# A change to a kernel

A Trainium2 kernel in raw Bass. Each change is traced through the code before it is run; then its result is given, and at the end why.

## The inputs

From the reference program:

~~~python
D_MODEL = 1024
BATCH = 1
SEQ = 512
DEPTH = 1
CHUNK = 64
Q_BLOCK = 128
FOX_HEADS = 8
FOX_HEAD_DIM = 64
FOX_WIDTH = FOX_HEADS * FOX_HEAD_DIM
GLA_HEADS = 4
GLA_KEY_DIM = 128
GLA_VAL_DIM = 256
GLA_QK_WIDTH = GLA_HEADS * GLA_KEY_DIM
GLA_V_WIDTH = GLA_HEADS * GLA_VAL_DIM
GLA_GATE_RANK = 16
GLA_GATE_TEMP = 16.0
GLA_NORM_EPS = 1e-5
PEER_HEADS = 8
PEER_N_KEYS = 128
PEER_N_EXPERTS = PEER_N_KEYS * PEER_N_KEYS
PEER_QUERY_DIM = 256
PEER_HALF = PEER_QUERY_DIM // 2
PEER_TOPK = 16
PEER_TOKEN_BLOCK = 128
ALPHA = (2.0 * DEPTH) ** 0.25
BETA = (8.0 * DEPTH) ** -0.25
LN_EPS = 1e-5
IN_SPLIT_SIZES = (FOX_WIDTH, FOX_WIDTH, FOX_WIDTH, FOX_HEADS,
                  GLA_QK_WIDTH, GLA_QK_WIDTH, GLA_V_WIDTH, GLA_V_WIDTH, GLA_GATE_RANK,
                  D_MODEL, D_MODEL)
IN_WIDTH = sum(IN_SPLIT_SIZES)
IN_SPLIT_POINTS = tuple(int(v) for v in np.cumsum(IN_SPLIT_SIZES)[:-1])
kernel_name = "hybrid_fox_gla_peer_block"
_drawn_inputs = setup_inputs
def setup_inputs(seed: int = 0) -> dict:
    key = jax.random.key(seed)
    ks = jax.random.split(key, 17)
    f32 = jnp.float32
    nrm = lambda k, shape: jax.random.normal(k, shape, f32)
    L = DEPTH
    return {
        "x": nrm(ks[0], (BATCH, SEQ, D_MODEL)),
        "w_in": nrm(ks[1], (L, D_MODEL, IN_WIDTH)) * D_MODEL ** -0.5,
        "fox_f_bias": 3.0 + 0.5 * nrm(ks[2], (L, FOX_HEADS)),
        "gla_gate_up": nrm(ks[3], (L, GLA_GATE_RANK, GLA_QK_WIDTH)) * GLA_GATE_RANK ** -0.5,
        "gla_gate_bias": 0.1 * nrm(ks[4], (L, GLA_QK_WIDTH)),
        "gla_norm_gain": 1.0 + 0.02 * nrm(ks[5], (L, GLA_HEADS, GLA_VAL_DIM)),
        "w_out_fox": nrm(ks[6], (L, FOX_WIDTH, D_MODEL)) * FOX_WIDTH ** -0.5,
        "w_out_gla": nrm(ks[7], (L, GLA_V_WIDTH, D_MODEL)) * GLA_V_WIDTH ** -0.5,
        "w_out": nrm(ks[8], (L, D_MODEL, D_MODEL)) * (D_MODEL ** -0.5 * BETA),
        "ln1_gain": 1.0 + 0.02 * nrm(ks[9], (L, D_MODEL)),
        "ln1_bias": 0.02 * nrm(ks[10], (L, D_MODEL)),
        "peer_w_query": nrm(ks[11], (L, D_MODEL, PEER_HEADS, PEER_QUERY_DIM)) * D_MODEL ** -0.5,
        "peer_sub_keys": nrm(ks[12], (L, PEER_HEADS, 2, PEER_N_KEYS, PEER_HALF)) * PEER_HALF ** -0.5,
        "peer_expert_u": nrm(ks[13], (L, PEER_N_EXPERTS, D_MODEL)) * D_MODEL ** -0.5,
        "peer_expert_v": nrm(ks[14], (L, PEER_N_EXPERTS, D_MODEL)) * BETA,
        "ln2_gain": 1.0 + 0.02 * nrm(ks[15], (L, D_MODEL)),
        "ln2_bias": 0.02 * nrm(ks[16], (L, D_MODEL)),
    }
def setup_inputs(seed=0):
    import zlib
    import numpy as np
    out = dict(_drawn_inputs(seed))
    spreads = {}
    factors = {'gla_norm_gain': 3.729, 'ln2_gain': 2.862, 'ln2_bias': 2.858}
    for name, (base, spread) in spreads.items():
        noise = np.random.default_rng([zlib.crc32(name.encode()), seed]).standard_normal(out[name].shape)
        drawn = base * np.exp(spread * noise) if base else spread * noise
        out[name] = __import__('jax').numpy.asarray(drawn.astype(out[name].dtype))
    for name, factor in factors.items():
        out[name] = (out[name] * factor).astype(out[name].dtype)
    return out
~~~

## The kernel

This version passes the check below. Parts that the changes do not touch are left out, as marked.

~~~python
from contextlib import ExitStack
import concourse.bass as bass
from concourse import mybir
ALU = mybir.AluOpType
ACT = mybir.ActivationFunctionType
AX = mybir.AxisListType
F32 = mybir.dt.float32
F32R = mybir.dt.float32r
BF16 = mybir.dt.bfloat16
U32 = mybir.dt.uint32
P = 128
D = 1024
S = 512
KC = D // P
TB = S // P
CHUNK = 64
NCH = S // CHUNK
FH, FD = 8, 64
GH, GK, GV = 4, 128, 256
# ... lines 20 to 37 left out
ND = S - P
# ... lines 39 to 59 left out
def build(nc, xT, x, mix_stream, fox_stream, small_w, fox_f_bias, gate_up, gate_bias, gla_gain,
          ln1_gain, ln1_bias, ln2_gain, ln2_bias, keysT, expert_uT, expert_v, out):
    gate_dram = nc.dram_tensor("gate_scratch", [NUNIT, P, NGB, UNIT * GB], F32, kind="Internal").ap()
    act_dram = nc.dram_tensor("activation_scratch", [NKEY, P, S], F32, kind="Internal").ap()
    with ExitStack() as ctx:
        origin = (nc.sbuf_base + 127) // 128 * 128
        ctx.enter_context(nc.sbuf_tensor("arena", [P, (411 * KIB // 2 + 128) // 4], F32))
        def at(name, shape, dt, kib):
            return nc.alloc_sbuf_tensor_at(name, shape, dt, offset=origin + int(kib * KIB))
# ... lines 69 to 71 left out
        x_hi = at("x_hi", [P, KC, S], F32R, 80)
        x_lo = at("x_lo", [P, KC, S], F32R, 96)
        Q = 112
        small_sb = at("small_sb", [P, KC, SMALL], F32, Q + 0)
        glrT = at("glrT", [GRANK + 1, S], F32, Q + 1.5)
        gate_up_sb = at("gate_up_sb", [GRANK + 1, GH * GK], F32, Q + 3.5)
        xT_raw = at("xT_raw", [P, KC, S], F32, Q + 48)
        f_hi = at("f_hi", [P, 4, S], F32R, Q + 0)
        f_lo = at("f_lo", [P, 4, S], F32R, Q + 8)
        fqT = at("fqT", [P, 4, S], F32, Q + 16)
        fkT = at("fkT", [P, 4, S], F32, Q + 24)
        fv = at("fv", [P, TB, 512], F32, Q + 32)
        kdec = at("kdec", [P, TB, 512], F32, Q + 40)
        gv = at("gv", [P, TB, D], F32, Q + 48)
        gqT = at("gqT", [P, GH, S], F32, Q + 64)
        la = at("la", [P, TB, 512], F32, Q + 72)
        probs = at("probs", [P, 4, S], F32, Q + 72)
        state = at("state", [P, 2, GH, GV], F32, Q + 16)
# ... lines 90 to 95 stand in the diff
        m_lo_parts = [at("m_lo_a", [P, 4, S], F32R, Q + 32), at("m_lo_b", [P, 4, S], F32R, Q + 80 + 3)]
        x1 = at("x1", [P, TB, D], F32, Q + 0)
        acc0 = at("acc0", [P, D], F32, Q + 16)
        ln_g1 = at("ln_g1", [P, D], F32, Q + 72)
        ln_b1 = at("ln_b1", [P, D], F32, Q + 76)
# ... lines 101 to 118 left out
        E = Q + 80
# ... lines 120 to 127 left out
        cum_hi = at("cum_hi", [FH, S], F32R, Q + 6)
        cum_lo = at("cum_lo", [FH, S], F32R, Q + 14)
        gla_gain_sb = at("gla_gain_sb", [P, D], F32, E + 3)
        cum = at("cum", [FH, S], F32, E + 7)
        logf = at("logf", [FH, S], F32, E + 9)
        logf2 = at("logf2", [FH, S], F32, E + 11)
        zero_row = at("zero_row", [FH, S], F32, Q + 72)
        tmp = at("tmp", [P, 2, S], F32, E + 9)
        pT = at("pT", [P, 2, S], F32, E + 9)
# ... lines 137 to 148 left out
        act_out = [at("act_out_a", [P, S], F32, Q + 56), at("act_out_b", [P, S], F32, Q + 58)]
# ... lines 150 to 152 left out
        etot = tiny[:, 80:112].rearrange("p (h c) -> p h c", h=GH)
# ... lines 154 to 159 left out
        sd = tiny[:, 220:224]
        f_bias = tiny[0:FH, 224:225]
        g0 = tiny[:, 64:64 + NPICK]
        token = tiny[:, 226:227]
        gsum = tiny[:, 232:240]
# ... lines 165 to 171 stand in the diff
        hi_done, split_done, quarter_used = sem("hi_done"), sem("split_done"), sem("quarter_used")
        const_made, pool_step = sem("const_made"), sem("pool_step")
        xt_in = [sem(f"xt_in{i}") for i in range(4)]
        small_in, gate_up_in, bias_in, gla_gain_in, gain_in = sem("small_in"), sem("gate_up_in"), sem("bias_in"), sem("gla_gain_in"), sem("gain_in")
        xt_hi, xt_split = sem("xt_hi"), sem("xt_split")
        sel_ready = sem("sel_ready")
# ... lines 178 to 184 stand in the diff
        rms_sqrt, silu_ready, o_gated = sem("rms_sqrt"), sem("silu_ready"), sem("o_gated")
        wout_done = sem("wout_done")
        oT_done, oT_hi, oT_split = sem("oT_done"), sem("oT_hi"), sem("oT_split")
        sig_ready, merged, m_hi_done, m_split = sem("sig_ready"), sem("merged"), sem("m_hi_done"), sem("m_split")
        x_in, ln_var, ln_sqrt, x1_ready, acc_ready = sem("x_in"), sem("ln_var"), sem("ln_sqrt"), sem("x1_ready"), sem("acc_ready")
        x1T_done, x1T_hi, x1T_split = sem("x1T_done"), sem("x1T_hi"), sem("x1T_split")
        q_evac, keys_in = sem("q_evac"), sem("keys_in")
        sc_done, sc_evac = sem("sc_done"), sem("sc_evac")
        best_ready, gate_exp, picks_ready, picks_turned = sem("best_ready"), sem("gate_exp"), sem("picks_ready"), sem("picks_turned")
        picks_evac, parts_ready, eidx_ready = sem("picks_evac"), sem("parts_ready"), sem("eidx_ready")
        gathered = [sem(f"gathered{i}") for i in range(GATHER)]
        act_got = [sem(f"act_got{i}") for i in range(NPICK // CHUNK_PICKS)]
        picked, value_split = sem("picked"), sem("value_split")
        oh_made, oh_ready, gm_done, gm_evac = sem("oh_made"), sem("oh_ready"), sem("gm_done"), sem("gm_evac")
        gm_written = [sem("gm_written_a"), sem("gm_written_b")]
        act_written = [sem("act_written_a"), sem("act_written_b")]
        gates_in = [sem("gates_in_a"), sem("gates_in_b")]
        act_in = [sem("act_in_a"), sem("act_in_b")]
        gelu_done, wt_mul, wt_hi_done, wt_done = sem("gelu_done"), sem("wt_mul"), sem("wt_hi_done"), sem("wt_done")
        ffn_done = sem("ffn_done")
        ln2_in, ln2_var, ln2_sqrt, y_ready, y_out = sem("ln2_in"), sem("ln2_var"), sem("ln2_sqrt"), sem("y_ready"), sem("y_out")
        act_step, dve_step = sem("act_step"), sem("dve_step")
        n_proj = 9 * 4
        first_merge = n_proj
        first_wout = first_merge + 4 * KC
        first_query = first_wout + 8
        first_expert = first_query + HP
        first_value = first_expert + NKEY
# ... lines 213 to 219 stand in the diff
            used = 0
            for h in range(halves):
                name, r = FILL[h // 2]
                if name == "gq":
                    used += h % 2
# ... lines 225 to 230 stand in the diff
            else:
                by_column = name in ("fq", "fk", "gq")
                eng.wait_ge(quarter_used, 4 * STREAMED.index(name) + (r + 1 if by_column else 4))
        def wait_split(eng, n):
            tile = n - first_expert
            if on_vector(tile):
                eng.wait_ge(value_split, sum(on_vector(k) for k in range(tile + 1)))
            else:
                eng.wait_ge(split_done, n + 1 - sum(on_vector(k) for k in range(tile + 1)))
        block = ctx.enter_context(nc.Block())
        @block.sync
        def _(sp):
# ... lines 243 to 251 left out
            for n in range(first_expert):
# ... lines 253 to 255 left out
                if first_merge <= n < first_wout and (n - first_merge) % 4 == 3:
                    load(n, fox_stream[(n - first_merge) // 4], 512)
# ... lines 258 to 269 left out
        def _(pool):
# ... lines 271 to 283 left out
            step(nc.gpsimd.affine_select(out=ident[:], in_=ident[:], compare_op=ALU.not_equal, fill=1.0, base=0,
                                         pattern=[[-1, P]], channel_multiplier=1))
            step(nc.gpsimd.affine_select(out=ident_b[:], in_=ident_b[:], compare_op=ALU.not_equal, fill=1.0, base=0,
                                         pattern=[[-1, P]], channel_multiplier=1))
            step(nc.gpsimd.affine_select(out=mask_b[:], in_=mask_b[:], compare_op=ALU.is_ge, fill=NEG, base=0,
                                         pattern=[[-1, P]], channel_multiplier=1))
            step(nc.gpsimd.affine_select(out=later[:], in_=later[:], compare_op=ALU.is_ge, fill=0.0, base=-1,
                                         pattern=[[-1, P]], channel_multiplier=1))
            step(nc.gpsimd.memset(later[CHUNK:P, 0:CHUNK], 0.0))
            step(nc.gpsimd.memset(chunk_ind[0:CHUNK, 0:1], 1.0))
            step(nc.gpsimd.memset(chunk_ind[CHUNK:P, 1:2], 1.0))
            step(nc.gpsimd.affine_select(out=head_sel_raw[:], in_=head_sel_raw[:], compare_op=ALU.not_equal, fill=-1.0, base=0,
# ... lines 296 to 304 left out
            for n in range(first_expert):
                fox = first_merge <= n < first_wout and (n - first_merge) % 4 == 3
                split_low(n, n % RING, 512 if fox else QW)
            acts = act_dram.rearrange("i j (t o) -> (i j t) o", o=1)
            rows = expert_v.rearrange("e p c -> (e p) c")
# ... lines 310 to 313 left out
            def gather_row(k):
                if k >= GATHER:
                    pool.wait_ge(picked, k - GATHER + 1)
                nc.gpsimd.indirect_dma_start(out=gat[:, k % GATHER, :], out_offset=None, in_=rows,
# ... lines 318 to 338 left out
        def _(pe):
            mm, tr = nc.tensor.matmul, nc.tensor.transpose
            def mm3(dst, l_hi, l_lo, r_hi, r_lo, first, last):
                mm(dst, l_lo, r_hi, start=first, stop=False)
                mm(dst, l_hi, r_lo, start=False, stop=False)
                return mm(dst, l_hi, r_hi, start=False, stop=last)
            quarter = [0]
            def columns(dst, a_hi, a_lo, kc=KC):
                n = quarter[0]
                pe.wait_ge(split_done, n + 1)
                s = n % RING
                for k in range(kc):
                    c = slice(k * P, (k + 1) * P)
                    ins = mm3(dst, w_hi[:, s, c], w_lo[:, s, c], a_hi[:, k, :], a_lo[:, k, :], k == 0, k == kc - 1)
                quarter[0] += 1
                return ins.then_inc(quarter_used, 1)
            def rows(dsts, a_hi, a_lo):
                for q in range(4):
                    n = quarter[0]
                    pe.wait_ge(split_done, n + 1)
                    s = n % RING
                    for kk in range(2):
                        k = 2 * q + kk
                        c = slice(kk * 512, kk * 512 + 512)
                        for t in range(TB):
                            r = slice(t * P, (t + 1) * P)
                            ins = mm3(dsts[t][:], a_hi[:, k, r], a_lo[:, k, r], w_hi[:, s, c], w_lo[:, s, c],
                                      k == 0, k == KC - 1)
                    ins.then_inc(quarter_used, 1)
                    quarter[0] += 1
                return ins
            pe.wait_ge(small_in, 16)
            for k in range(KC):
                if k % 2 == 0:
                    pe.wait_ge(xt_in[k // 2], 16)
                ins = mm(bank[7][0:SMALL, :], small_sb[:, k, :], xT_raw[:, k, :], start=(k == 0), stop=(k == KC - 1))
            ins.then_inc(small_done, 1)
            for u, name in enumerate(PT_UNITS):
                b = bank[4 * (u % 2):4 * (u % 2) + 4]
                if u == 0:
                    pe.wait_ge(xt_split, KC)
# ... lines 380 to 384 left out
                if name in ("fq", "fk", "gq"):
                    for c in range(4):
                        columns(b[c][:], x_hi, x_lo)
                elif name == "z":
                    pe.wait_ge(gate_up_in, 32)
                    for t in range(TB):
                        mm(b[t][:], glrT[:, t * P:(t + 1) * P], gate_up_sb[:], start=True, stop=True).then_inc(aux_done, 1)
                elif name == "sfx":
                    pe.wait_ge(la_ready, TB)
                    pe.wait_ge(const_made, 1)
                    for t in range(TB):
                        mm(b[t][:], later[:], la[:, t, :], start=True, stop=True).then_inc(aux_done, 1)
                elif name == "tot":
                    for h in range(GH):
                        for t in range(TB):
                            ins = mm(b[h][:, 2 * t:2 * t + 2], la[:, t, h * GK:(h + 1) * GK], chunk_ind,
                                     start=True, stop=True)
                        ins.then_inc(aux_done, 1)
# ... lines 403 to 421 stand in the diff
                            pe.wait_ge(split_done, n + 1)
                        c = slice(k * P, (k + 1) * P)
                        ins = mm3(dst[:], w_hi[:, n % RING, c], w_lo[:, n % RING, c], x_hi[:, k, :], x_lo[:, k, :],
                                  k == 0, k == KC - 1)
                        if k == KC - 1:
                            ins.then_inc(quarter_used, 1)
                    else:
                        n = 4 * STREAMED.index(name) + k // 2
                        if r == 0 and k % 2 == 0:
                            pe.wait_ge(split_done, n + 1)
                        c, t = slice(k % 2 * 512, k % 2 * 512 + 512), slice(r * P, (r + 1) * P)
                        ins = mm3(dst[:], x_hi[:, k, t], x_lo[:, k, t], w_hi[:, n % RING, c], w_lo[:, n % RING, c],
# ... lines 434 to 442 stand in the diff
                    pe.wait_ge(sel_ready, 1)
                if i < NS:
                    h, qb = divmod(i, TB)
                    p0, c = place(h)
                    w = (qb + 1) * P
# ... lines 448 to 450 left out
                    mm(L[:, 0:w], fqT[p0:p0 + 64, c, qb * P:w], fkT[p0:p0 + 64, c, 0:w], start=True, stop=False)
                    mm(L[:, qb * P:w], ident_b[:], mask_b[:], start=False, stop=False)
                    mm(L[:, 0:w], head_sel[:, h, :], cum_lo[:, 0:w], start=False, stop=False)
                    mm(L[:, 0:w], head_sel[:, h, :], cum_hi[:, 0:w], start=False, stop=True).then_inc(fox_logits, 1)
                if 3 <= i < NS + 3:
# ... lines 456 to 463 left out
                if i >= 4:
                    s = i - 4
                    h, qb = divmod(s, TB)
                    p0, c = place(h)
                    pe.wait_ge(fox_pT, s + 1)
                    if h % 2 == 0 and qb == 0 and c >= 2:
                        pe.wait_ge(fox_split, c - 1)
                    for kb in range(qb + 1):
# ... lines 472 to 479 stand in the diff
                if c == 1:
# ... lines 481 to 490 stand in the diff
                        t, p0 = r // 2, CHUNK * (r % 2)
# ... lines 492 to 502 stand in the diff
                for t in range(TB):
                    ins = tr(bank[v][:, t * P:(t + 1) * P], o[:, t, v * P:(v + 1) * P], ident[:])
                ins.then_inc(oT_done, 1)
            for d in range(KC):
                b = bank[4 * (d % 2):4 * (d % 2) + 4]
# ... lines 508 to 511 left out
                columns(b[0][:], x_hi, x_lo)
                columns(b[1][:], x_hi, x_lo)
                if d == 0:
                    pe.wait_ge(oT_split, KC)
# ... lines 516 to 524 left out
            pe.wait_ge(merged, KC - 1)
            for t in range(TB):
                r = slice(t * P, (t + 1) * P)
                for half in range(2):
                    for k in range(KC):
# ... lines 530 to 534 left out
                        ins = mm3(bank[2 * t + half][:], m_hi[:, k, r], m_lo_parts[k // 4][:, k % 4, r],
                                  w_hi[:, n % RING, c], w_lo[:, n % RING, c], k == 0, k == KC - 1)
                        if t == TB - 1 and k % 2 == 1:
                            ins.then_inc(quarter_used, 1)
                        elif k == KC - 1:
# ... lines 540 to 543 left out
            quarter[0] += 8
            pe.wait_ge(x1T_split, 2 * TB)
            for c in range(HP):
                if c >= 4:
                    pe.wait_ge(q_evac, c - 3)
                columns(bank[4 + c % 4][:], x_hi, x_lo)
            pe.wait_ge(q_evac, HP)
            pe.wait_ge(keys_in, 16)
            def key_scores(t):
                for g in range(4):
                    if t >= 1:
                        pe.wait_ge(sc_evac, 4 * (t - 1) + g + 1)
                    for j in range(4):
                        hp = 4 * g + j
                        ins = mm(bank[4 + g][:, j * P:(j + 1) * P], qT[:, t, hp, :], keys[:, hp, :],
                                 start=True, stop=True)
                    ins.then_inc(sc_done, 1)
            def score_tile(tile):
# ... lines 562 to 566 left out
                for c in range(KC):
                    w = slice(c * P, (c + 1) * P)
                    ins = mm3(bank[tile % 2][:], w_hi[:, s, w], w_lo[:, s, w], x_hi[:, c, :], x_lo[:, c, :],
                              c == 0, c == KC - 1)
                ins.then_inc(quarter_used, 1)
# ... lines 572 to 579 left out
            def gate_group(g):
# ... lines 581 to 583 left out
                for j in range(GT):
                    dst = bank[4 + g % 4][:, j * P:(j + 1) * P]
                    for part in (2, 1, 0):
                        ins = mm(dst, oh_j[:, g % 2, j // 2, :, j % 2], oh_gate[:, g % 2, part, j // 2, :, j % 2],
# ... lines 588 to 606 left out
            for v in range(NKEY - TAIL_TILES):
# ... lines 608 to 612 left out
                ins.then_inc(quarter_used, 1)
# ... lines 614 to 622 left out
        def _(sc):
# ... lines 624 to 630 left out
            def round_quarter(n, slot, width, land, free):
                sc.wait_ge(landed[slot % STAGE], land)
                if free is not None:
                    sc.wait_ge(quarter_used, free)
                act_f(w_hi[:, slot, 0:width], stage[:, slot % STAGE, 0:width], ACT.Copy).then_inc(hi_done, 1)
            def ahead(n):
                for m in range(next_hi[0], n + 1):
                    fox = first_merge <= m < first_wout and (m - first_merge) % 4 == 3
                    round_quarter(m, m % RING, 512 if fox else QW, 16 * (m // STAGE + 1),
                                  m - RING + 1 if m >= RING else None)
                next_hi[0] = max(next_hi[0], n + 1)
# ... lines 642 to 645 left out
            for k in range(KC):
                if k % 2 == 0:
                    sc.wait_ge(xt_in[k // 2], 16)
                if k == 4:
                    ahead(0)
                act_f(x_hi[:, k, :], xT_raw[:, k, :], ACT.Copy).then_inc(xt_hi, 1)
            ahead(3)
            sc.wait_ge(const_made, 1)
            sc.wait_ge(small_done, 1)
            act_f(glrT[0:GRANK, :], bank[7][32:32 + GRANK, :], ACT.Copy).then_inc(glr_ready, 1)
# ... lines 656 to 658 left out
            step(act_f(logf2[:], logf2[:], ACT.Exp, scale=-1.0))
            act_f(logf2[:], logf2[:], ACT.Ln, bias=1.0).then_inc(ff_ready, 1)
            act_f(head_sel[:], head_sel_raw[:], ACT.Copy).then_inc(sel_ready, 1)
            for u, name in enumerate(PT_UNITS):
                for r in range(4):
                    b = bank[4 * (u % 2) + r]
                    seen = 4 * sum(x not in AUX for x in PT_UNITS[:u])
                    ahead(seen + 5 + (r if name in ("fq", "fk") else 0 if name in AUX else 3))
                    wait_product(sc, name, r)
                    if name == "fq":
                        if r == 0:
                            sc.wait_ge(xt_split, KC)
                        act_f(fqT[:, r, :], b[:], ACT.Copy, scale=FD ** -0.5).then_inc(proj_evac, 1)
                    elif name == "fk":
                        act_f(fkT[:, r, :], b[:], ACT.Copy).then_inc(proj_evac, 1)
                    elif name == "fv":
                        act_f(fv[:, r, :], b[:], ACT.Copy).then_inc(proj_evac, 1)
                    elif name == "z":
# ... lines 677 to 680 left out
                        step(act_f(la[:, r, :], b[:], ACT.Copy))
                        step(act_f(tmp[:, r % 2, :], la[:, r, :], ACT.Abs))
                        step(act_f(tmp[:, r % 2, :], tmp[:, r % 2, :], ACT.Exp, scale=-1.0))
                        act_f(tmp[:, r % 2, :], tmp[:, r % 2, :], ACT.Ln, bias=1.0).then_inc(proj_evac, 1)
                    elif name == "sfx":
                        if r == 0:
                            sc.wait_ge(la_ready, TB)
                        act_f(kdec[:, r, :], b[:], ACT.Exp, scale=1.0 / GATE_TEMP).then_inc(proj_evac, 1)
                    elif name == "tot":
                        act_f(etot[:, r, :], b[:, 0:NCH], ACT.Exp, scale=1.0 / GATE_TEMP).then_inc(proj_evac, 1)
# ... lines 691 to 705 stand in the diff
                    sc.wait_ge(fox_max, i + 1)
                    if i >= 4:
                        sc.wait_ge(fox_turned, i - 3)
                    act_f(probs[:, i % 4, 0:w], fox_bank[i % 2][:, 0:w], ACT.Exp, bias=negmax[:, i:i + 1],
                          accum_out=psums[:, i:i + 1]).then_inc(fox_exp, 1)
                if 3 <= i < NS + 3:
                    s = i - 3
                    w = (s % TB + 1) * P
                    sc.wait_ge(fox_turned, s + 1)
# ... lines 715 to 734 stand in the diff
                                    accum_out=ss[:, 4 * t + 2 * half + j:4 * t + 2 * half + j + 1])
# ... lines 736 to 747 stand in the diff
            def round_merged(d):
                sc.wait_ge(merged, d + 1)
                act_f(m_hi[:, d, :], sig_b[:, d % 2, :], ACT.Copy).then_inc(m_hi_done, 1)
            for d in range(KC):
                b = bank[4 * (d % 2):4 * (d % 2) + 4]
                if d >= 2:
                    sc.wait_ge(merged, d - 1)
                ahead(first_merge + 4 * d + 5)
                sc.wait_ge(quarter_used, first_merge + 4 * d + 1)
# ... lines 757 to 759 left out
                ahead(first_merge + 4 * d + 7)
                if d >= 2:
                    sc.wait_ge(m_split, d - 1)
                sc.wait_ge(quarter_used, first_merge + 4 * d + 2)
                act_f(sig_b[:, d % 2, :], b[1][:], ACT.Sigmoid).then_inc(sig_ready, 1)
            sc.wait_ge(quarter_used, first_wout)
            sc.dma_start(x1[:], x.rearrange("(t p) d -> p t d", p=P)).then_inc(x_in, 16)
            ahead(first_wout + 7)
            round_merged(KC - 1)
            sc.dma_start(keys[:], keysT).then_inc(keys_in, 16)
            sc.wait_ge(m_split, KC)
            sc.dma_start(ln_g1[:], ln1_gain.broadcast_to([P, D])).then_inc(gain_in, 16)
            sc.dma_start(ln_b1[:], ln1_bias.broadcast_to([P, D])).then_inc(gain_in, 16)
            def round_x1(t):
                for half in range(2):
                    sc.wait_ge(x1T_done, 2 * t + half + 1)
                    act_f(x_hi[:, 4 * half:4 * half + 4, t * P:(t + 1) * P],
                          bank[2 * t + half][:].rearrange("p (k t) -> p k t", k=4), ACT.Copy).then_inc(x1T_hi, 1)
# ... lines 778 to 782 left out
            ahead(first_query + 1)
            round_x1(TB - 1)
            for c in range(HP):
                ahead(first_query + c + 5)
                sc.wait_ge(quarter_used, first_query + c + 1)
                act_f(qT[:, :, c, :], bank[4 + c % 4][:].rearrange("p (t n) -> p t n", t=TB), ACT.Copy).then_inc(q_evac, 1)
                if c == 0:
                    act_f(acc0[:], x1[:, 0, :], ACT.Copy, scale=ALPHA).then_inc(acc_ready, 1)
            for t in range(TB):
                for g in range(4):
                    sc.wait_ge(sc_done, 4 * t + g + 1)
                    act_f(score[t][:, 4 * g:4 * g + 4, :],
                          bank[4 + g][:].rearrange("p (a n) -> p a n", a=4), ACT.Copy).then_inc(sc_evac, 1)
# ... lines 796 to 798 left out
            def evac_picks(t):
                r = slice((t - 1) * P, t * P)
                sc.wait_ge(picks_turned, t)
                act_f(pick_keys[:, :, r], bank[2][:, 0:2 * P].rearrange("p (a t) -> p a t", a=2), ACT.Copy)
                act_f(gate_parts[:, 0, r], bank[2][:, 2 * P:3 * P], ACT.Copy).then_inc(picks_evac, 1)
            def gelu_tile(t):
                sc.wait_ge(quarter_used, first_expert + t + 1)
# ... lines 806 to 811 left out
            def evac_group(g):
# ... lines 813 to 816 left out
                act_f(gstage[b % 2][:, :, GT * j:GT * j + GT],
                      bank[4 + g % 4][:].rearrange("p (t i) -> p i t", t=GT), ACT.Copy).then_inc(gm_evac, 1)
# ... lines 819 to 822 left out
            def load_unit(u):
# ... lines 824 to 827 left out
                sc.dma_start(act[:, u % 2], act_dram[UNIT * u:UNIT * u + UNIT, :, P:S].rearrange("c p t -> p c t")
                             ).then_inc(act_in[u % 2], 16)
            def round_weight(v):
                sc.wait_ge(wt_mul, v + 1)
                if v >= WT:
                    sc.wait_ge(quarter_used, first_value + v - WT + 1)
                act_f(wt_hi[:, v % WT, :], act[:, v // UNIT % 2, v % UNIT, :], ACT.Copy).then_inc(wt_hi_done, 1)
            last_group_tile = FIRST_GATE + GATE_SPAN - 1
            for t in range(NKEY):
# ... lines 837 to 841 left out
                ahead(first_expert + t + 4)
# ... lines 843 to 855 left out
            for v in range(1, NKEY):
                round_weight(v)
                if v + 3 < NKEY:
                    ahead(first_value + v + 3)
# ... lines 860 to 871 left out
        def _(dve):
# ... lines 873 to 878 left out
            for k in range(KC):
                dve.wait_ge(xt_hi, k + 1)
                v.tensor_tensor(x_lo[:, k, :], xT_raw[:, k, :], x_hi[:, k, :], ALU.subtract).then_inc(xt_split, 1)
# ... lines 882 to 887 left out
            for r in range(TB):
                dve.wait_ge(proj_evac, 8 + r + 1)
                v.scalar_tensor_tensor(out=la[:, r, :], in0=la[:, r, :], scalar=0.0, in1=tmp[:, r % 2, :],
                                       op0=ALU.min, op1=ALU.subtract).then_inc(la_ready, 1)
            NS = FH * TB
            for i in range(NS + 5):
                if i < NS:
# ... lines 895 to 905 stand in the diff
                    dve.wait_ge(fox_exp, s + 1)
                    step(v.reciprocal(recips[:, s:s + 1], psums[:, s:s + 1]))
                    v.tensor_scalar(probs[:, s % 4, 0:w], probs[:, s % 4, 0:w], recips[:, s:s + 1], None,
                                    ALU.mult).then_inc(fox_norm, 1)
                if i >= 5 and (i - 5) % 8 == 7:
                    c = (i - 5) // 8
                    dve.wait_ge(fox_hi, c + 1)
# ... lines 913 to 927 stand in the diff
            dve.wait_ge(gla_gain_in, 16)
            for t in range(TB):
                for h in range(GH):
                    c = slice(h * GV, (h + 1) * GV)
                    ins = v.scalar_tensor_tensor(out=o[:, t, c], in0=o[:, t, c], scalar=rs[:, 4 * t + h:4 * t + h + 1],
# ... lines 933 to 942 stand in the diff
            def split_merged(d):
                dve.wait_ge(m_hi_done, d + 1)
                v.tensor_tensor(m_lo_parts[d // 4][:, d % 4, :], sig_b[:, d % 2, :], m_hi[:, d, :],
                                ALU.subtract).then_inc(m_split, 1)
            for d in range(KC):
                b = bank[4 * (d % 2):4 * (d % 2) + 4]
                dve.wait_ge(sig_ready, 2 * d + 2)
                dve.wait_ge(quarter_used, first_merge + 4 * d + 4)
                v.tensor_tensor(sig_a[:, d % 2, :], sig_a[:, d % 2, :], b[3][:], ALU.mult)
                step(v.tensor_tensor(sig_b[:, d % 2, :], sig_b[:, d % 2, :], b[2][:], ALU.mult))
# ... lines 953 to 955 left out
            split_merged(KC - 1)
# ... lines 957 to 961 left out
            def norm_apply(src, t, gain, bias, var, sqrt, done):
                dve.wait_ge(var, t + 1)
                v.scalar_tensor_tensor(out=src, in0=src, scalar=mv[:, t, 0:1], in1=gain[:],
                                       op0=ALU.subtract, op1=ALU.mult)
                dve.wait_ge(sqrt, t + 1)
                step(v.reciprocal(sd[:, t:t + 1], sd[:, t:t + 1]))
                v.scalar_tensor_tensor(out=src, in0=src, scalar=sd[:, t:t + 1], in1=bias[:],
                                       op0=ALU.mult, op1=ALU.add).then_inc(done, 1)
            def split_x1(t):
                for half in range(2):
                    dve.wait_ge(x1T_hi, 2 * t + half + 1)
                    k = slice(4 * half, 4 * half + 4)
                    v.tensor_tensor(x_lo[:, k, t * P:(t + 1) * P], bank[2 * t + half][:].rearrange("p (k t) -> p k t", k=4),
                                    x_hi[:, k, t * P:(t + 1) * P], ALU.subtract).then_inc(x1T_split, 1)
            dve.wait_ge(x_in, 16)
            dve.wait_ge(gain_in, 32)
            for t in range(TB):
                for half in range(2):
                    if t < TB - 1:
                        dve.wait_ge(wout_done, 2 * t + half + 1)
                    else:
                        dve.wait_ge(quarter_used, first_wout + 4 * half + 4)
                    c = slice(half * 512, half * 512 + 512)
                    ins = v.scalar_tensor_tensor(out=x1[:, t, c], in0=x1[:, t, c], scalar=ALPHA, in1=bank[2 * t + half][:],
                                                 op0=ALU.mult, op1=ALU.add)
# ... lines 987 to 994 left out
            def add_pick(k):
# ... lines 996 to 998 left out
                v.scalar_tensor_tensor(out=acc0[:], in0=gat[:, k % GATHER, :], scalar=weight[:, k:k + 1], in1=acc0[:],
                                       op0=ALU.mult, op1=ALU.add).then_inc(picked, 1)
            def weigh_picks(c):
                r = slice(c * CHUNK_PICKS, (c + 1) * CHUNK_PICKS)
                dve.wait_ge(act_got[c], 16 * CHUNK_PICKS)
                step(v.tensor_tensor(weight[:, r], weight[:, r], g0[:, r], ALU.mult))
# ... lines 1005 to 1034 left out
            def decode(t):
# ... lines 1036 to 1040 left out
                for a in range(2):
# ... lines 1042 to 1044 left out
                    ins = v.tensor_tensor(eq, eq, ti[:, :, a, :].unsqueeze(2).broadcast_to(square), ALU.mult)
# ... lines 1046 to 1048 left out
            def finish_gates(t):
# ... lines 1050 to 1054 left out
                if t == 0:
                    step(v.tensor_tensor(g0.rearrange("p (h k) -> p h k", h=PH), gx, share, ALU.mult))
                else:
                    v.tensor_tensor(gx, gx, share, ALU.mult).then_inc(picks_ready, 1)
# ... lines 1059 to 1067 left out
            step(v.scalar_tensor_tensor(out=spare[:], in0=ijg[:, 0, 0, :], scalar=float(NKEY), in1=ijg[:, 0, 1, :],
                                        op0=ALU.mult, op1=ALU.add))
            v.tensor_copy(eidx[:], spare[:])
            step(v.tensor_scalar(spare[:], spare[:], float(S), None, ALU.mult))
# ... lines 1072 to 1086 left out
            def one_hots(g):
# ... lines 1088 to 1093 left out
                for part in range(3):
                    ins = v.tensor_tensor(oh_gate[:, g % 2, part], oh_i[:, g % 2],
                                          by_pair(gate_parts[:, part, tok]), ALU.mult)
# ... lines 1097 to 1101 left out
            def weigh(w):
# ... lines 1103 to 1107 left out
                v.tensor_tensor(a, a, gates[:, u % 2, :, k, :], ALU.mult).then_inc(wt_mul, 1)
# ... lines 1109 to 1139 left out
            for t in range(1, TB):
                for half in range(2):
                    c = slice(half * 512, half * 512 + 512)
                    dve.wait_ge(ffn_done, 2 * (t - 1) + half + 1)
                    ins = v.scalar_tensor_tensor(out=x1[:, t, c], in0=x1[:, t, c], scalar=ALPHA, in1=bank[2 * t + half][:],
                                                 op0=ALU.mult, op1=ALU.add)
# ... lines 1146 to 1148 left out
def kernel(**inputs):
# ... lines 1150 to 1156 left out
    widths = [512, 512, 512, FH, GH * GK, GH * GK, D, D, GRANK, D, D]
    at = [sum(widths[:i]) for i in range(len(widths))]
    fq, fk, fv, ff, gq, gk, gv, gg, glr, mga, mgb = [w_in[:, a:a + n] for a, n in zip(at, widths)]
# ... lines 1160 to 1162 left out
    def rows(w, half, q):
        return w[2 * P * q:2 * P * (q + 1), 512 * half:512 * half + 512].reshape(2, P, 512).transpose(1, 0, 2).reshape(P, 1024)
    quarters = [columns(fq, c) for c in range(4)] + [columns(fk, c) for c in range(4)]
    quarters += [rows(fv, 0, q) for q in range(4)] + [rows(gk, 0, q) for q in range(4)]
    quarters += [columns(gq, c) for c in range(4)]
    quarters += [rows(w, half, q) for w in (gv, gg) for half in range(2) for q in range(4)]
    w_gla, w_fox, w_out = of("w_out_gla"), of("w_out_fox"), of("w_out")
    for d in range(D // P):
        quarters += [columns(mga, d), columns(mgb, d), columns(w_gla, d)]
    quarters += [rows(w_out, half, q) for half in range(2) for q in range(4)]
    w_query = of("peer_w_query").reshape(D, HP * P)
    quarters += [columns(w_query, c) for c in range(HP)]
    arrays = {
        "xT": x.reshape(S, KC, P).transpose(2, 1, 0),
        "x": x.reshape(S, D),
        "mix_stream": np.stack(quarters),
        "fox_stream": np.stack([columns(w_fox, d) for d in range(D // P)]),
        "small_w": np.concatenate([ff, ff, ff, ff, glr], axis=1).reshape(KC, P, SMALL).transpose(1, 0, 2),
# ... lines 1181 to 1187 left out
        "expert_uT": of("peer_expert_u").reshape(NKEY, NKEY, KC, P).transpose(0, 3, 2, 1).reshape(NKEY, P, D),
# ... lines 1189 to 1194 left out
    out = nc.dram_tensor("out_0", (S, D), F32, kind="ExternalOutput").ap()
    build(nc, out=out, **args)
    r = run_bass_kernel_spmd(nc, [{f"in_{k}": a for k, a in arrays.items()}], core_ids=[0])
    return r.results[0]["out_0"].reshape(1, S, D)
~~~

## The check

Each version is built for the chip and then run in the instruction-level simulator with its race detector on. The run must end, and the outputs must be finite and agree with the reference within bounds. A version can fail by a data race, a semaphore race, a deadlock, NaN or inf, wrong values, a read of memory that it has not written, or a refusal by the build. The simulator fills memory that was never written with NaN and refuses most reads of bytes that still belong to an earlier tile. The race detector takes semaphore waits and drains, with what follows from them, as order. Queue order serves between TensorE's matmuls and transposes, except in the row-tile case below; on another engine it does not order a compute instruction's write after an earlier compute instruction's read, whatever the distance. It also counts as data races, when nothing orders them, two engines on one PSUM bank and 32-partition quadrant, reads included; two matmuls from different row tiles of one tiling mode into one bank and quadrant; and two Pool instructions in which different Q7 cores both read or both write the same 16 partitions, the cores being counted from each operand's start partition. A wait on an engine's compute instruction covers its earlier compute instructions. Most reads of SBUF or PSUM bytes last written under another tensor's name are refused, padding included.

## Change 1, to the kernel above

~~~diff
--- before.py
+++ after.py
@@ -90,6 +90,7 @@
         o = at("o", [P, TB, D], F32, Q + 24)
         o_hi = at("o_hi", [P, KC, S], F32R, Q + 40)
         o_lo = at("o_lo", [P, KC, S], F32R, Q + 56)
+        silu_a = at("silu_a", [P, TB, S], F32, Q + 72)
         sig_a = at("sig_a", [P, 2, S], F32, Q + 72)
         sig_b = at("sig_b", [P, 2, S], F32, Q + 76)
         m_hi = at("m_hi", [P, KC, S], F32R, Q + 16)
@@ -165,7 +166,8 @@
         grec = tiny[:, 240:248]
         bank = [ctx.enter_context(nc.psum_tensor(f"bank{i}", [P, 512], F32)) for i in range(8)]
         fox_bank = [bank[0], bank[1]]
-        fill_bank = [bank[2], bank[7]]
+        fill_bank = [bank[2 if p % 2 == 0 else 7] for p in range(5 * TB)] + [bank[4], bank[5], bank[7], bank[6]]
+        o_bank = [[bank[4], bank[5]], [bank[6], bank[3]]]
         def sem(name):
             return ctx.enter_context(nc.semaphore(name))
         landed = [sem(f"landed{i}") for i in range(STAGE)]
@@ -178,7 +180,7 @@
         small_done, glr_ready, ff_ready, cum_ready = sem("small_done"), sem("glr_ready"), sem("ff_ready"), sem("cum_ready")
         aux_done, proj_evac = sem("aux_done"), sem("proj_evac")
         la_ready, kdec_ready = sem("la_ready"), sem("kdec_ready")
-        fill_evac = sem("fill_evac")
+        fill_done, fill_evac = sem("fill_done"), sem("fill_evac")
         fox_logits, fox_max, fox_exp, fox_norm = sem("fox_logits"), sem("fox_max"), sem("fox_exp"), sem("fox_norm")
         fox_turned, fox_pT, fox_pv, fox_hi, fox_split = sem("fox_turned"), sem("fox_pT"), sem("fox_pv"), sem("fox_hi"), sem("fox_split")
         kv_done, state_done, o_read, o_evac = sem("kv_done"), sem("state_done"), sem("o_read"), sem("o_evac")
@@ -213,7 +215,8 @@
         PT_UNITS = ["fq", "fk", "z", "fv", "sfx", "tot"]
         AUX = ["z", "sfx", "tot"]
         FILL = [("gk", r) for r in range(TB)] + [("gq", r) for r in range(TB)]
-        FILL += [("gv0", r) for r in range(TB)] + [("gv1", r) for r in range(TB)]
+        FILL += [(name, r) for name in ("gv0", "gv1", "gg0", "gg1") for r in range(TB)]
+        FILL_LAG = 2
         STREAMED = ["fq", "fk", "fv", "gk", "gq", "gv0", "gv1", "gg0", "gg1"]
         first_fill = 4 * STREAMED.index("gk")
         def fill_quarters_used(halves):
@@ -225,6 +228,14 @@
                 elif r == TB - 1:
                     used += 2
             return used
+        def wait_fill(eng, p):
+            name, r = FILL[p]
+            if name == "gq":
+                eng.wait_ge(quarter_used, first_fill + 4 + r + 1)
+            elif r == TB - 1:
+                eng.wait_ge(quarter_used, 4 * STREAMED.index(name) + 4)
+            else:
+                eng.wait_ge(fill_done, sum(q != "gq" and rr < TB - 1 for q, rr in FILL[:p + 1]))
         def wait_product(eng, name, r):
             if name in AUX:
                 eng.wait_ge(aux_done, 4 * AUX.index(name) + r + 1)
@@ -403,19 +414,24 @@
                 else:
                     rows(b, x_hi, x_lo)
             NS = FH * TB
-            assert len(FILL) * 2 == NS
+            assert 8 * TB == NS
             pe.wait_ge(proj_evac, 4 * PT_UNITS.index("sfx") + 3)
             def place(h):
                 return 64 * (h % 2), h // 2
-            def fill(i):
+            def fill(i, quarters=range(4)):
                 p, half = divmod(i, 2)
                 name, r = FILL[p]
-                dst = fill_bank[p % 2]
-                if half == 0 and 2 <= p < 2 + TB:
+                dst = fill_bank[p]
+                opens = half == 0 and quarters[0] == 0
+                if opens and 2 <= p < 2 + TB:
                     pe.wait_ge(kdec_ready, p - 1)
-                elif half == 0 and p >= 2 + TB:
+                elif opens and 2 + TB <= p < 5 * TB:
                     pe.wait_ge(fill_evac, p - 1 - TB)
-                for k in range(4 * half, 4 * half + 4):
+                elif opens and p == 5 * TB + 2:
+                    pe.wait_ge(fill_evac, 4 * TB)
+                elif opens and p >= 5 * TB:
+                    pe.wait_ge(o_evac, TB if p == 5 * TB + 3 else TB - 1)
+                for k in [4 * half + q for q in quarters]:
                     if name == "gq":
                         n = first_fill + 4 + r
                         if k == 0:
@@ -434,9 +450,11 @@
                                   k == 0, k == KC - 1)
                         if r == TB - 1 and k % 2 == 1:
                             ins.then_inc(quarter_used, 1)
+                        elif r < TB - 1 and k == KC - 1:
+                            ins.then_inc(fill_done, 1)
             for i in range(NS + 4):
-                if i < NS:
-                    fill(i)
+                if FILL_LAG <= i < NS + FILL_LAG:
+                    fill(i - FILL_LAG)
                 if i == 0:
                     pe.wait_ge(proj_evac, 4 * len(PT_UNITS))
                     pe.wait_ge(cum_ready, 1)
@@ -472,8 +490,6 @@
                         ins = mm(bank[5 + c % 2][p0:p0 + 64, qb * P:(qb + 1) * P], fv[:, kb, h * FD:(h + 1) * FD],
                                  pT[:, s % 2, kb * P:(kb + 1) * P], start=(kb == 0), stop=(kb == qb))
                     ins.then_inc(fox_pv, 1)
-            quarter[0] += 16
-            pe.wait_ge(fill_evac, 3 * TB)
             pe.wait_ge(kdec_ready, TB)
             pe.wait_ge(fox_pT, NS)
             for c in range(NCH + 1):
@@ -481,10 +497,13 @@
                     pe.wait_ge(fox_split, 4)
                 for h in range(GH):
                     if c < NCH:
+                        fill(NS + c, [h])
                         t, p0 = c // 2, CHUNK * (c % 2)
-                        if c >= 1:
-                            pe.wait_ge(state_done, 4 * (c - 1) + h + 1)
-                        mm(bank[h][:, 0:GV], kdec[p0:p0 + CHUNK, t, h * GK:(h + 1) * GK],
+                        if c == 0 and h == 0:
+                            pe.wait_ge(fill_evac, 3 * TB)
+                        if 4 * c + h >= 2:
+                            pe.wait_ge(state_done, 4 * c + h - 1)
+                        mm(bank[h % 2][:, 0:GV], kdec[p0:p0 + CHUNK, t, h * GK:(h + 1) * GK],
                            gv[p0:p0 + CHUNK, t, h * GV:(h + 1) * GV], start=True, stop=True).then_inc(kv_done, 1)
                     if c >= 1:
                         r = c - 1
@@ -492,11 +511,11 @@
                         if r % 2 == 0 and t >= 2 and h == 0:
                             pe.wait_ge(o_evac, t - 1)
                         pe.wait_ge(state_done, 4 * r + h + 1)
-                        mm(bank[4 + 2 * (t % 2) + h // 2][p0:p0 + CHUNK, (h % 2) * GV:(h % 2 + 1) * GV],
+                        mm(o_bank[t % 2][h // 2][p0:p0 + CHUNK, (h % 2) * GV:(h % 2 + 1) * GV],
                            gqT[:, h, r * CHUNK:(r + 1) * CHUNK], state[:, r % 2, h, :], start=True, stop=True).then_inc(o_read, 1)
-            rows(bank[0:4], x_hi, x_lo)
-            pe.wait_ge(o_evac, TB)
-            rows(bank[4:8], x_hi, x_lo)
+            for i in range(2 * 5 * TB, 2 * len(FILL)):
+                fill(i)
+            quarter[0] += 24
             for v in range(KC):
                 if v % 4 == 0:
                     pe.wait_ge(o_gated, v + 4)
@@ -691,15 +710,16 @@
             NS = FH * TB
             def evac_fill(p):
                 name, r = FILL[p]
-                b = fill_bank[p % 2]
-                sc.wait_ge(fox_logits, 2 * p + 2)
+                wait_fill(sc, p)
                 if name == "gq":
-                    act_f(gqT[:, r, :], b[:], ACT.Copy, scale=GK ** -0.5).then_inc(fill_evac, 1)
+                    act_f(gqT[:, r, :], fill_bank[p][:], ACT.Copy, scale=GK ** -0.5).then_inc(fill_evac, 1)
+                elif name == "gg0":
+                    act_f(silu_a[:, r, :], fill_bank[p][:], ACT.Silu).then_inc(fill_evac, 1)
                 else:
                     c = 512 * (name == "gv1")
                     if p == 2 * TB:
                         sc.wait_ge(xt_split, KC)
-                    act_f(gv[:, r, c:c + 512], b[:], ACT.Copy).then_inc(fill_evac, 1)
+                    act_f(gv[:, r, c:c + 512], fill_bank[p][:], ACT.Copy).then_inc(fill_evac, 1)
             for i in range(NS + 5):
                 if i < NS:
                     w = (i % TB + 1) * P
@@ -715,20 +735,23 @@
                     if s >= 2:
                         sc.wait_ge(fox_pv, s - 1)
                     act_f(pT[:, s % 2, 0:w], bank[3 + s % 2][:, 0:w], ACT.Copy).then_inc(fox_pT, 1)
-                if i % 2 == 0 and TB <= i // 2 - 1 < len(FILL):
-                    evac_fill(i // 2 - 1)
-                ahead(first_fill + fill_quarters_used(min(max(i - 1, 0), NS)) + 7)
+                done = i - FILL_LAG
+                if done % 2 == 0 and TB <= done // 2 - 1 < 4 * TB:
+                    evac_fill(done // 2 - 1)
+                ahead(first_fill + fill_quarters_used(min(max(done, 0), NS)) + 7)
                 if i >= 5 and (i - 5) % 8 == 7:
                     c = (i - 5) // 8
                     sc.wait_ge(fox_pv, i - 4)
                     act_f(f_hi[:, c, :], bank[5 + c % 2][:], ACT.Copy).then_inc(fox_hi, 1)
             sc.dma_start(gla_gain_sb[:], gla_gain.broadcast_to([P, D])).then_inc(gla_gain_in, 16)
             for t in range(TB):
+                ahead(first_fill + fill_quarters_used(NS + 2 * t + 1) + 7)
+                evac_fill(4 * TB + t)
                 sc.wait_ge(o_read, 8 * (t + 1))
                 if t >= 1:
                     sc.wait_ge(o_evac, t)
                 for half in range(2):
-                    b = bank[4 + 2 * (t % 2) + half]
+                    b = o_bank[t % 2][half]
                     act_f(o[:, t, half * 512:half * 512 + 512], b[:], ACT.Copy)
                     for j in range(2):
                         ins = act_f(tmp[:, half, j * GV:(j + 1) * GV], b[:, j * GV:(j + 1) * GV], ACT.Square,
@@ -736,12 +759,13 @@
                 ins.then_inc(o_evac, 1)
             sc.wait_ge(o_evac, TB)
             act_f(rs, ss, ACT.Sqrt, bias=eps_col, scale=1.0 / GV).then_inc(rms_sqrt, 1)
-            for r in range(8):
-                ahead(first_merge - 8 + 8 + 4 * (r // 4))
-                wait_product(sc, f"gg{r // 4}", r % 4)
+            for r in range(TB):
+                p = 5 * TB + r
+                ahead(first_fill + fill_quarters_used(2 * p + 2) + 7)
+                wait_fill(sc, p)
                 if r >= 2:
-                    sc.wait_ge(o_gated, r - 1)
-                act_f(tmp[:, r % 2, :], bank[r][:], ACT.Silu).then_inc(silu_ready, 1)
+                    sc.wait_ge(o_gated, TB + r - 1)
+                act_f(tmp[:, r % 2, :], fill_bank[p][:], ACT.Silu).then_inc(silu_ready, 1)
             for v in range(KC):
                 sc.wait_ge(oT_done, v + 1)
                 act_f(o_hi[:, v, :], bank[v][:], ACT.Copy).then_inc(oT_hi, 1)
@@ -895,11 +919,12 @@
                     w = (i % TB + 1) * P
                     dve.wait_ge(fox_logits, i + 1)
                     v.tensor_reduce(negmax[:, i:i + 1], fox_bank[i % 2][:, 0:w], AX.X, ALU.max, negate=True).then_inc(fox_max, 1)
-                if i % 2 == 0 and 0 <= i // 2 - 1 < TB:
-                    r = i // 2 - 1
+                done = i - FILL_LAG
+                if done % 2 == 0 and 0 <= done // 2 - 1 < TB:
+                    r = done // 2 - 1
                     dve.wait_ge(proj_evac, 4 * PT_UNITS.index("sfx") + r + 1)
-                    dve.wait_ge(fox_logits, 2 * r + 2)
-                    v.tensor_tensor(kdec[:, r, :], fill_bank[r % 2][:], kdec[:, r, :], ALU.mult).then_inc(kdec_ready, 1)
+                    wait_fill(dve, r)
+                    v.tensor_tensor(kdec[:, r, :], fill_bank[r][:], kdec[:, r, :], ALU.mult).then_inc(kdec_ready, 1)
                 if 1 <= i < NS + 1:
                     s = i - 1
                     w = (s % TB + 1) * P
@@ -913,15 +938,16 @@
                     v.tensor_tensor(f_lo[:, c, :], bank[5 + c % 2][:], f_hi[:, c, :], ALU.subtract).then_inc(fox_split, 1)
             for c in range(NCH):
                 for h in range(GH):
+                    kv = bank[h % 2][:, 0:GV]
                     dve.wait_ge(kv_done, 4 * c + h + 1)
                     if c >= 2:
                         dve.wait_ge(o_read, 4 * (c - 2) + h + 1)
                     if c == 0:
-                        v.tensor_copy(state[:, 0, h, :], bank[h][:, 0:GV]).then_inc(state_done, 1)
+                        v.tensor_copy(state[:, 0, h, :], kv).then_inc(state_done, 1)
                     else:
                         dve.wait_ge(state_done, 4 * (c - 1) + h + 1)
                         v.scalar_tensor_tensor(out=state[:, c % 2, h, :], in0=state[:, 1 - c % 2, h, :],
-                                               scalar=etot[:, h, c:c + 1], in1=bank[h][:, 0:GV],
+                                               scalar=etot[:, h, c:c + 1], in1=kv,
                                                op0=ALU.mult, op1=ALU.add).then_inc(state_done, 1)
             dve.wait_ge(rms_sqrt, 1)
             step(v.reciprocal(rs, rs))
@@ -933,10 +959,15 @@
                                                  in1=gla_gain_sb[:, c], op0=ALU.mult, op1=ALU.mult)
             step(ins)
             for r in range(8):
-                dve.wait_ge(silu_ready, r + 1)
                 half, t = divmod(r, TB)
                 c = slice(half * 512, half * 512 + 512)
-                v.tensor_tensor(o[:, t, c], o[:, t, c], tmp[:, r % 2, :], ALU.mult).then_inc(o_gated, 1)
+                if half == 0:
+                    dve.wait_ge(fill_evac, 3 * TB + t + 1)
+                    gate = silu_a[:, t, :]
+                else:
+                    dve.wait_ge(silu_ready, t + 1)
+                    gate = tmp[:, t % 2, :]
+                v.tensor_tensor(o[:, t, c], o[:, t, c], gate, ALU.mult).then_inc(o_gated, 1)
             for k in range(KC):
                 dve.wait_ge(oT_hi, k + 1)
                 v.tensor_tensor(o_lo[:, k, :], bank[k][:], o_hi[:, k, :], ALU.subtract).then_inc(oT_split, 1)
~~~

### Trace

1. Hunks in order.
- `silu_a` [P,4,512] F32 at Q+72..80 KiB, over `la`, `probs`, `sig_a`, `sig_b`.
- `fill_bank`: p<20 alternates banks 2 and 7; p=20..23 use 4, 5, 7, 6. `o_bank` = [[4,5],[6,3]].
- New semaphore `fill_done`. FILL grows to 24 entries (gk 0-3, gq 4-7, gv0 8-11, gv1 12-15, gg0 16-19, gg1 20-23). `FILL_LAG` = 2.
- `wait_fill` picks `quarter_used` or `fill_done`.
- PE `fill` takes `quarters` and new opening waits, and runs two trips late. The GLA loop interleaves gg0 and puts kv into `bank[h % 2]`. gg1 follows through `fill`; `quarter[0] += 24`.
- ACT: `evac_fill` gains gg0, the `ahead` targets change, and the gg1 Silu loop has 4 trips.
- DVE: kdec is lagged, kv is read from `bank[h % 2]`, and gating reads `silu_a` or `tmp`.

2. Counts. `first_fill` = 12. `quarter_used` runs: gk r=3 13..16, gq 17..20, gv0 21..24, gv1 25..28, gg0 29..32, gg1 33..36. `wait_fill` gives 16 for p=3, 17 for p=4, 24 for p=11, 32 for p=19 and 36 for p=23, each the increment on the last matmul of that product. `fill_done` counts the r<3 entries that are not gq: p=2 gives 3, p=8 gives 4, p=16 gives 10, p=22 gives 15. `quarter[0]` ends at 12+24 = 36 = `first_merge`. In the GLA loop `fill(32+c, [h])` has p = 16+c//2 and k = 4(c%2)+h, so k runs 0..7 in order and `opens` holds at h=0 of even c.

3. Fill bank reuse. `fill_evac` value v is the evacuation of p = v+3. The wait `fill_evac, p - 1 - TB` is the evacuation of p-2, the last user of the same bank, for p=6..19. For p=2..5, `kdec_ready, p - 1` is the DVE read of p-2. For p=22 (bank 7), `fill_evac, 4 * TB` = 16 is p=19, the last bank 7 user. For p=20, 21, `o_evac` 3 covers t=2 in banks 4, 5. For p=23, `o_evac` 4 covers t=3 in bank 6. Every overwrite has its wait.

4. Does the lag deadlock the fox loop? PE at trip i runs `fill(i-2)`, so p opens at trip 2p+2 and ends at 2p+3. ACT evacuates p at trip 2p+4, so PE opening p needs ACT trip 2p, whose exp needs `fox_logits` 2p+1, already issued. p=15 is evacuated at trip 34 ≤ 36. For p=2, PE at trip 6 needs `kdec_ready` 1, from DVE trip 4, after `fox_logits` 5 and fill p=0 (PE trip 3). Available.

5. `ahead`. The old product p ran on PE trips 2p, 2p+1 with target `fill_quarters_used(i-1)`; the new target uses i-2 halves while PE has run i-1 halves by trip i. The offset +7 frees quarter m-RING+1; RING is left out, but the wout stage holds 8 quarters at once, so RING ≥ 8 and the wait is at most 12+used. With `done` halves, PE finished them at trip i-1: no cycle. Supply: gv0 needs quarters 20..23 from PE trip 18, k=0 needing 20. ACT trip 17 has done=15, used = 4+3 = 7, target 26. Ample. gg0 needs 28..31: ACT trip 34 has used=16, target 35, waiting on `quarter_used` 28, reached at PE trip 33. Quarters 32..35 are rounded by then too. In the t loop, t=3 has halves 39, used 18, target 37, waiting on 30, reached at c=6, h=3, which needs `o_evac` 1 and `fill_evac` 14, both earlier in ACT order. The gg1 loop targets 39, 39, 39, 43, with waits of 32 and 36; 36 needs `o_evac` 4 and `fill_evac` 16, already issued.

6. GLA loop liveness. ACT t: `evac_fill(16+t)` needs PE through c=2t+1, then `o_read` 8(t+1) needs c=2t+2. At c=2t+2, h=0, PE opens p=17+t needing `fill_evac` 12+t, earlier than ACT's current one. At c=5, r=4, t=2: `o_evac` 1, given after c=2. At c=7: `o_evac` 2, after c=4. `fill_evac` 12 at c=0 comes from ACT trip 34. No cycle.

7. `o_bank[1][1]` is bank 3, last read by the pT copy; `pe.wait_ge(fox_pT, NS)` closes it. Banks 5, 6 are covered by `fox_split, 4` at c==1. The two row halves of an o bank are column tiles with K=128 from partition 0, and ACT reads after all 8.

8. kv in banks 0 and 1. Product n = 4c+h writes bank h%2 after `state_done` n-1, which is the DVE read of product n-2, the last user of that bank. This wait also covers the matmul n-2 itself through `kv_done`, so the row-tile switch (p0 0 to 64 at c=1, h=0, against n=2) is semaphore-ordered. The last fox exp on banks 0, 1 precedes `fox_pT` 32 on ACT; the DVE max precedes that exp by `fox_max`. The removed wait `state_done, 4(c-1)+h+1` = n-3 is weaker than the new one. `state` overwrite keeps `o_read`.

9. `silu_a` over `probs`. The first write is p=16 on ACT, after `wait_fill` → `fill_done` 10, a PE increment at c=1. PE had waited `fox_pT` 32 before that loop, and that ACT instruction follows all exps and `fox_turned` 32. So every `probs` transpose, the DVE normalise feeding it (its wait is in lines left out), and the exps are ordered first. DVE reads `silu_a[:, t]` after `fill_evac` 13+t, which is p=16+t, under the same name. The later `sig_a` write: `silu_a` reads end at `o_gated` 4; PE waits `o_gated` 4 and 8 before the oT transposes, and the sigmoid waits a later `quarter_used`. Ordered. Silu from PSUM to SBUF on ScalarE is a legal operand pair; no space is added.

10. `tmp` in the gg1 loop. r=0, 1 overwrite the Square outputs after `sc.wait_ge(o_evac, TB)`. r=2 waits `o_gated` 5, the DVE trip r=4 reading `tmp[:, 0]`; r=3 waits 6, reading `tmp[:, 1]`. DVE reads `tmp[:, t % 2]` after `silu_ready` t+1. Columns match: half 0 takes gg0, half 1 takes gg1.

11. oT transposes. Banks 0..3 at v=0 wait `o_gated` 4: banks 0, 1 were read before `state_done` 32 (waited at c=8); bank 2 (p=18) and bank 3 (`o_evac` 4, waited for p=23) are covered. Banks 4..7 wait `o_gated` 8, after `silu_ready` 4.

12. `gv` reads: the moved `fill_evac, 3 * TB` precedes the first kv matmul; `gqT` is covered by it too. `x_hi`, `x_lo` are untouched until later stages.

13. Weighing. No fault was met in counts, bank reuse, aliasing or liveness. The riskiest new access is the `silu_a` write over `probs`, closed by `pe.wait_ge(fox_pT, NS)` chained through `wait_fill(sc, p)`; next is the two-bank kv ring, closed by `state_done, 4 * c + h - 1`. RING and some of the split waits are left out. The version should pass.

Verdict before the run: it passes the check (chance of passing: 82 in 100).

### Result

The version passed the check. It also gave the right result on a Trainium2 chip.

## Why change 1 passed

A near version failed with a data race:

~~~text
PsumBankConflict: PSUM bank conflict (core 0): DVE READ(bank0) and the earlier PE WRITE(bank0) both use PSUM bank 0, partitions 0-31, and nothing orders them: the earlier instruction is PE instruction #1006 and engine DVE is only synchronized with PE instructions through #1005.
Prior Instruction I-3428 :  PE Matmult wait:S[fill_evac]>=12 out=[dt.float32@bank0_set+256:[[512, 128], [1, 256]]] in=[dt.float32@gv_64_set+256:[[4096, 64], [1, 256]], dt.float32@kdec_63_set+128:[[2048, 64], [1, 128]]] start_tensor_calc=True stop_tensor_calc=True tile_size=(64, 128) tile_position=(0, 0)  update:S[kv_done]++1
[cut]
~~~

From that version to this one (the hunks that bear on the fault; one other is left out):

~~~diff
--- before.py
+++ after.py
@@ -495,14 +496,13 @@
                 if c == 1:
                     pe.wait_ge(fox_split, 4)
-                if c < NCH:
-                    fill(NS + c)
                 for h in range(GH):
                     if c < NCH:
+                        fill(NS + c, [h])
                         t, p0 = c // 2, CHUNK * (c % 2)
-                        if c == 0:
+                        if c == 0 and h == 0:
                             pe.wait_ge(fill_evac, 3 * TB)
-                        if c >= 1:
-                            pe.wait_ge(state_done, 4 * (c - 1) + h + 1)
-                        mm(bank[h // 2][:, (h % 2) * GV:(h % 2 + 1) * GV], kdec[p0:p0 + CHUNK, t, h * GK:(h + 1) * GK],
+                        if 4 * c + h >= 2:
+                            pe.wait_ge(state_done, 4 * c + h - 1)
+                        mm(bank[h % 2][:, 0:GV], kdec[p0:p0 + CHUNK, t, h * GK:(h + 1) * GK],
                            gv[p0:p0 + CHUNK, t, h * GV:(h + 1) * GV], start=True, stop=True).then_inc(kv_done, 1)
                     if c >= 1:
@@ -939,5 +939,5 @@
             for c in range(NCH):
                 for h in range(GH):
-                    kv = bank[h // 2][:, (h % 2) * GV:(h % 2 + 1) * GV]
+                    kv = bank[h % 2][:, 0:GV]
                     dve.wait_ge(kv_done, 4 * c + h + 1)
                     if c >= 2:
~~~

The tightest place is the GLA kv ring. The change gives up banks 2 and 3 for kv, so four heads share banks 0 and 1; before it, each head had `bank[h]`, guarded by `state_done, 4 * (c - 1) + h + 1`.

The rule comes from the Trainium skill, "PSUM — Partial Sum Buffer": two engines on one bank and quadrant at once collide, even at disjoint columns. The message applies the same rule.

The near version packed heads as `bank[h // 2][:, (h % 2) * GV:(h % 2 + 1) * GV]`, with no `state_done` wait at c=0. The prior instruction I-3428 writes `bank0_set+256` under `fill_evac>=12`, which is c=0, h=1. The message has DVE synchronized through #1005 only, so the read is likely the `tensor_copy` for c=0, h=0, released by `kv_done` 1. It reads columns 0..255 while PE writes 256..511 of bank 0.

The passing version writes `bank[h % 2][:, 0:GV]`, so consecutive products n = 4c+h alternate banks. `pe.wait_ge(state_done, 4 * c + h - 1)` holds product n until DVE has finished product n-2, the last reader of that bank: h=2 waits for 1, h=3 for 2, and n=31 for 30. While DVE reads product n, PE can write only the other kv bank.

The trace in hindsight. Step 8 decided it, although step 13 ranked the kv ring second, behind `silu_a`. Step 5's count of halves holds: with `fill(i - FILL_LAG)`, PE has run i-1 halves by the end of trip i, and the i-2 that the target counts by the end of trip i-1. Step 5 also rested on an inference from the wout stage, "RING ≥ 8", since RING is left out; its targets 26, 35, 37, 39 and 43 recount correctly. Step 9 relied on a left-out wait between the DVE normalise and the transposes. The simulator run ended without deadlock or race, which settles both doubts for the check; the chip run gave the right result.

To carry over. When a change squeezes PSUM products into fewer banks, check for each matmul that a wait covers the last reader on another engine of that bank and quadrant, including the first trip; disjoint columns of one bank give no protection.
